# A change to a kernel

A Trainium2 kernel in raw Bass for eight cores. Each change is traced through the code before it is run; then its result is given, and at the end why.

## The reference

~~~python
import jax, jax.numpy as jnp
from jax import lax
D_MODEL = 4096
BATCH = 4
SEQ = 4096
DEPTH = 1
D_MIX = D_MODEL
W_A = D_MIX // 2
W_B = D_MIX - W_A
CONV_A = 3
CONV_B = 31
D_IN = 4 * W_A + 3 * W_B
SPLITS = (W_A, 2 * W_A, 3 * W_A, 4 * W_A, 4 * W_A + W_B, 4 * W_A + 2 * W_B)
EPS = 1e-6
def _rmsnorm(x, g):
    xf = x.astype(jnp.float32)
    y = xf * lax.rsqrt(jnp.mean(xf * xf, axis=-1, keepdims=True) + EPS)
    return (y * g.astype(jnp.float32)).astype(x.dtype)
def _layernorm(x, g, b):
    xf = x.astype(jnp.float32)
    mu = jnp.mean(xf, axis=-1, keepdims=True)
    xc = xf - mu
    var = jnp.mean(xc * xc, axis=-1, keepdims=True)
    y = xc * lax.rsqrt(var + EPS) * g.astype(jnp.float32) + b.astype(jnp.float32)
    return y.astype(x.dtype)
def _causal_depthwise_conv(u, w):
    k, ch = w.shape
    return lax.conv_general_dilated(
        u, w[:, None, :].astype(u.dtype),
        window_strides=(1,), padding=((k - 1, 0),),
        dimension_numbers=("NWC", "WIO", "NWC"),
        feature_group_count=ch)
def setup_inputs(seed: int = 0) -> dict:
    key = jax.random.key(seed)
    ks = jax.random.split(key, 14)
    f32 = jnp.float32
    x = jax.random.normal(ks[0], (BATCH, SEQ, D_MODEL), f32)
    c = jax.random.normal(ks[1], (BATCH, D_MODEL), f32)
    norm_g = 1.0 + 0.01 * jax.random.normal(ks[2], (DEPTH, D_MODEL), f32)
    w_ada = 0.5 * D_MODEL ** -0.5 * jax.random.normal(ks[3], (DEPTH, D_MODEL, 3 * D_MODEL), f32)
    b_ada = 0.01 * jax.random.normal(ks[4], (DEPTH, 3 * D_MODEL), f32)
    w_in = D_MODEL ** -0.5 * jax.random.normal(ks[5], (DEPTH, D_MODEL, D_IN), f32)
    conv_a_w = CONV_A ** -0.5 * jax.random.normal(ks[6], (DEPTH, CONV_A, W_A), f32)
    conv_b_w = CONV_B ** -0.5 * jax.random.normal(ks[7], (DEPTH, CONV_B, W_B), f32)
    conv_b_b = 0.01 * jax.random.normal(ks[8], (DEPTH, W_B), f32)
    ln_b_g = 1.0 + 0.01 * jax.random.normal(ks[9], (DEPTH, W_B), f32)
    ln_b_b = 0.01 * jax.random.normal(ks[10], (DEPTH, W_B), f32)
    w_out = D_MIX ** -0.5 * jax.random.normal(ks[11], (DEPTH, D_MIX, D_MODEL), f32)
    final_g = 1.0 + 0.01 * jax.random.normal(ks[12], (D_MODEL,), f32)
    return {"x": x, "c": c, "norm_g": norm_g, "w_ada": w_ada, "b_ada": b_ada,
            "w_in": w_in, "conv_a_w": conv_a_w, "conv_b_w": conv_b_w,
            "conv_b_b": conv_b_b, "ln_b_g": ln_b_g, "ln_b_b": ln_b_b,
            "w_out": w_out, "final_g": final_g}
def reference(x, c, norm_g, w_ada, b_ada, w_in, conv_a_w, conv_b_w, conv_b_b,
              ln_b_g, ln_b_b, w_out, final_g):
    c_act = jax.nn.silu(c)
    for l in range(DEPTH):
        mod = c_act @ w_ada[l] + b_ada[l]
        shift, scale, gate = jnp.split(mod, 3, axis=-1)
        h = _rmsnorm(x, norm_g[l]) * (1.0 + scale[:, None, :]) + shift[:, None, :]
        proj = jnp.einsum("bsd,de->bse", h, w_in[l])
        a_b, a_c, a_x, a_z, b_v, b_g, b_z = jnp.split(proj, SPLITS, axis=-1)
        y_a = a_b * _causal_depthwise_conv(a_c * a_x, conv_a_w[l]) * jax.nn.silu(a_z)
        u = b_v * jax.nn.sigmoid(b_g)
        u = _causal_depthwise_conv(u, conv_b_w[l]) + conv_b_b[l]
        y_b = jax.nn.silu(_layernorm(u, ln_b_g[l], ln_b_b[l])) * jax.nn.silu(b_z)
        y = jnp.concatenate([y_a, y_b], axis=-1)
        x = x + gate[:, None, :] * jnp.einsum("bse,ed->bsd", y, w_out[l])
    return _rmsnorm(x, final_g)
~~~

## The kernel

This version passes the check below. Parts that the changes do not touch are left out, as marked.

~~~python
from contextlib import ExitStack
import itertools
import numpy as np
import concourse.bass as bass
import concourse.mybir as mybir
from concourse.bass_utils import run_bass_kernel_spmd
F32 = mybir.dt.float32
BF16 = mybir.dt.bfloat16
ALU = mybir.AluOpType
AF = mybir.ActivationFunctionType
AX = mybir.AxisListType
EPS = 1e-6
CONV_A = 3
CONV_B = 31
HALO = 32
TAPS = 12
TH = 1024
T = 512
STEPS = 7
EARLY = 8
ROWS_AT = 12
W_EARLY = 4
SEGS = ("ab", "ac", "ax", "az", "bv", "bg", "bz")
def build_program(D, NTOK):
    KC = D // 128
    WA = D // 2
    CA = WA // 128
    NH = NTOK // TH
    NG = NTOK // T
    SEG = {sg: i * CA for i, sg in enumerate(SEGS)}
    NW = 3
    NADA = 3
    NSH = 4
    ACH = D // 2
    nc = bass.Bass("TRN2", target_bir_lowering=False, dynamic_dma_scratch_size=8192)
    def din(name, shape):
        return nc.dram_tensor(name, shape, F32, kind="ExternalInput").ap()
# ... lines 38 to 54 left out
    outT = nc.dram_tensor("outT", [KC, 128, NTOK], F32, kind="ExternalOutput").ap()
    zd = nc.dram_tensor("zd", [NH, CA, 128, TH], F32).ap()
    azd = nc.dram_tensor("azd", [NH, CA, 128, TH], F32).ap()
    vd = nc.dram_tensor("vd", [NH, CA, 128, TH], F32).ap()
    yd = nc.dram_tensor("yd", [KC, 128, NTOK], BF16).ap()
    woc = nc.dram_tensor("woc", [KC, 128, KC * 128], BF16).ap()
    loads, units, smalls = [], [], []
    last_unit, last_small, small_in = {}, {}, {}
    def load(what, c):
        loads.append((what, c))
        return len(loads) - 1
    def unit(ld, hf):
        units.append((loads[ld][0], loads[ld][1], hf, ld))
        last_unit[ld] = len(units) - 1
    def small(ld):
        smalls.append((loads[ld][0], loads[ld][1], ld))
        last_small[ld] = len(smalls) - 1
        small_in[len(units) - 1] = len(smalls) - 1
# ... lines 73 to 88 left out
    U_LAST = len(units)
    LN_UNIT = {1: (0, 0), 2: (0, 1)}
# ... lines 91 to 98 left out
    NU = len(units)
    NL = len(loads)
    NO = NG * KC
# ... lines 102 to 108 left out
    def conv_steps(n):
        return CONV_B + 3 if n % 2 == 0 else CONV_B
    ends = list(itertools.accumulate(conv_steps(n) for n in range(2 * CA)))
    plan, before, done = [], [], 0
# ... lines 113 to 126 left out
    with ExitStack() as st:
        def sb(name, shape, dt=F32):
            return st.enter_context(nc.sbuf_tensor(name, shape, dt))
        def sem(name):
            return st.enter_context(nc.semaphore(name))
        hx = sb("hx", [128, KC, TH])
        h16 = hx[:].bitcast(BF16)
        ws = [sb("ws%d" % i, [128, KC, 128], BF16) for i in range(NW)]
        ar = sb("ar", [128, 13384])
# ... lines 136 to 184 left out
        pr = [st.enter_context(nc.psum_tensor("pr%d" % i, [128, TH], F32)) for i in range(3)]
        pm = st.enter_context(nc.psum_tensor("pm", [128, TH], F32))
        def swc(sg, c):
            i = SEGS.index(sg)
            return sw[:, i, c:c + 1]
        def pms(k):
            return pm[:, (k % 2) * T:(k % 2) * T + HALO]
# ... lines 192 to 206 left out
        d_xr = [sem("d_xr%d" % i) for i in range(4)]
        d_out = [sem("d_out%d" % i) for i in range(KC)]
        p_u, p_h, p_o, p_rs, p_ss = (sem(n) for n in ("p_u", "p_h", "p_o", "p_rs", "p_ss"))
        a_c, a_hsq, a_sq0, a_rs = (sem(n) for n in ("a_c", "a_hsq", "a_sq0", "a_rs"))
# ... lines 211 to 218 left out
        v_s2, v_t2, v_ln, v_n, v_yb = (sem(n) for n in ("v_s2", "v_t2", "v_ln", "v_n", "v_yb"))
        v_ox, v_ss, v_so, v_fin = (sem(n) for n in ("v_ox", "v_ss", "v_so", "v_fin"))
        NCONST = 10
        def evac(u):
            sg, c, hf, ld = units[u]
            n = 2 * c + hf + 1
            if sg == "ln":
                return (a_mean, hf + 1) if c == 0 else (v_ln, 3 * hf + 1)
            return {"bg": (a_bt, n), "bv": (v_bv, n), "ac": (a_ac, n), "ax": (v_ax, n), "ab": (v_ab, n),
                    "bz": (a_raw, raw_no.get((sg, c, hf), 0) + 1),
                    "az": (a_raw, raw_no.get((sg, c, hf), 0) + 1)}[sg]
        def small_evac(k):
            sg, c, ld = smalls[k]
            return {"bg": (a_htb, 2 * c + 1), "bv": (v_hbv, 2 * c + 2), "ac": (a_hta, c + 1), "ax": (v_hax, 2 * c + 2),
                    "ab": (v_hab, c + 1), "az": (a_hz, c + 1), "bz": (a_hz, CA + c + 1),
                    "ga0": (a_hga, 2 * c + 1), "ga1": (a_hga, 2 * c + 2)}[sg]
# ... lines 235 to 238 left out
        def program_pe(e):
            def mean_rows(k, src, w):
                if k > 0:
                    e.wait_ge(v_rs, 2 * k - 1)
                for t in range(0, w, T):
                    n = min(T, w - t)
                    ins = e.matmul(pm[:, t:t + n], lhsT=ones[:], rhs=src[:, t:t + n], start=True, stop=True)
                ins.then_inc(p_rs, 1)
            def ln_sums(u):
                sg, which, hf, ld = units[u]
                e.wait_ge(*evac(u - 3))
                if hf == 0:
                    e.wait_ge(v_s2, 2 * CA)
                    src = (s1, s2)[which]
                else:
                    e.wait_ge(v_t2, 2 * CA)
                    src = (t1, t2)[which]
                for t in (0, T):
                    ins = e.matmul(pr[u % 3][:, t:t + T], lhsT=ones[:], rhs=src[:, t:t + T], start=True, stop=True)
                ins.then_inc(p_u, 1)
# ... lines 259 to 289 left out
            def row_sums(g):
                e.wait_ge(v_ss, (KC - 1) * (g + 1))
                e.wait_ge(*small_evac(len(smalls) - 1))
                e.wait_ge(*small_evac(len(smalls) - 2))
                if g >= 2:
                    e.wait_ge(v_so, 2 * (g - 2) + 1)
                e.matmul(pm[:, (g % 2) * T:(g % 2 + 1) * T], lhsT=ones[:], rhs=ss[g % 2], start=True,
                         stop=True).then_inc(p_ss, 1)
# ... lines 298 to 304 left out
            for kc in range(KC):
                e.wait_ge(v_h0, kc + 1)
                for s in range(3):
                    for t in (0, T):
                        ins = e.matmul(pr[s][:, t:t + T], lhsT=ws[s][:, kc, :], rhs=h16[:, kc, t:t + T],
                                       start=(kc == 0), stop=(kc == KC - 1))
                    if kc == KC - 1:
                        ins.then_inc(p_u, 1)
            for u in range(3, NU):
                if units[u][0] == "ln":
                    ln_sums(u)
                else:
                    product(u)
                if u == ROWS_AT:
                    e.wait_ge(v_x1, KC)
                    mean_rows(2, rs, TH)
            for o in range(NO):
                g, d = divmod(o, KC)
                if o < 6:
                    e.wait_ge(*evac(NU - 3 + o // 2))
                else:
                    e.wait_ge(v_ox, o - 5)
                i = NL + o
                e.wait_ge(d_w[i % NW], 16 * (i // NW + 1))
                b = 2 * ((NU + o // 2) % 3) + o % 2
                if o == 0:
                    e.wait_ge(d_ya, 64)
                elif d == 0 and g >= 2:
                    e.wait_ge(d_y[g % 2], 64)
                for kc in range(KC):
                    if o == 0 and kc >= CA:
                        e.wait_ge(v_yb, kc - CA + 1)
                    ins = e.matmul(pr[b // 2][:, (b % 2) * T:(b % 2 + 1) * T], lhsT=ws[i % NW][:, kc, :],
                                   rhs=h16[:, kc, (g % 2) * T:(g % 2 + 1) * T], start=(kc == 0), stop=(kc == KC - 1))
                ins.then_inc(p_o, 1)
                if d == 0 and g > 0:
                    row_sums(g - 1)
            row_sums(NG - 1)
        def program_act(e):
            def rsq(k, dst):
                e.wait_ge(v_rs, 2 * k + 1)
                e.activation(out=dst, in_=dst, func=AF.Sqrt).then_inc(a_rs, 1)
            def store_raw(r):
                sg, c, hf = raws[r]
                e.wait_ge(a_raw, r + 1)
                src = (zst3 if r >= RAW_P3 else zst)[r % 2]
                e.dma_start(out=(zd if sg == "bz" else azd)[hf, c], in_=src).then_inc(d_zs[r % 2], 16)
            def raw(r):
                u = unit_no[raws[r]]
                e.wait_ge(p_u, u + 1)
                if r >= 2:
                    e.wait_ge(d_zs[r % 2], 16 * (r // 2))
                else:
                    e.wait_ge(v_dot, 2 * KC)
                if r in (RAW_P3, RAW_P3 + 1):
                    e.wait_ge(v_conv, NH * CA)
                e.activation(out=(zst3 if r >= RAW_P3 else zst)[r % 2], in_=pr[u % 3][:], func=AF.Copy).then_inc(a_raw, 1)
                if r not in (0, RAW_P3):
                    store_raw(r - 1)
            def shift_part(sg, c, scale=1.0):
                k = small_no[(sg, c)]
                e.wait_ge(p_h, k + 1)
                return e.activation(out=swc(sg, c), in_=pms(k)[:, 1:2], func=AF.Copy, scale=scale)
            def gate_column(half, c):
                k = small_no[("ga%d" % half, c)]
                d = 2 * c + half
                e.wait_ge(p_h, k + 1)
                e.activation(out=mod[:, 2 * KC + d:2 * KC + d + 1], in_=pms(k)[:, 1:2], func=AF.Identity,
                             bias=bada_s[:, 2 * KC + d:2 * KC + d + 1]).then_inc(a_hga, 1)
            def ln_mean(hf):
                u = unit_no[("ln", 0, hf)]
                e.wait_ge(p_u, u + 1)
                if hf == 0:
                    e.wait_ge(v_s2, 2 * CA)
                else:
                    e.wait_ge(v_ln, 3)
                e.activation(out=mean, in_=pr[u % 3][:], func=AF.Copy, scale=1.0 / WA).then_inc(a_mean, 1)
            def ln_root(hf):
                e.wait_ge(v_ln, 3 * hf + 2)
                e.activation(out=lnr, in_=lnr, func=AF.Sqrt).then_inc(a_ln, 1)
            def ln_silu(hf, c):
                n = hf * CA + c
                m = CA + n
                e.wait_ge(d_zl[n % 2], 16 * (n // 2 + 1))
                e.wait_ge(a_hz, CA + c + 1)
                e.activation(out=act_r[n % 2], in_=act_r[n % 2], func=AF.Silu, bias=swc("bz", c)).then_inc(a_z, 1)
                e.wait_ge(v_n, n + 1)
                e.activation(out=vb[m % 2], in_=vb[m % 2], func=AF.Silu, scale=lng[:, c:c + 1],
                             bias=lnb[:, c:c + 1]).then_inc(a_s, 1)
            e.wait_ge(d_c, 16)
            e.activation(out=cbc, in_=cbc, func=AF.Silu).then_inc(a_c, 1)
            e.wait_ge(d_xh, 16)
            e.activation(out=sqh, in_=xh[:], func=AF.Square).then_inc(a_hsq, 1)
            for kc in range(KC):
                e.wait_ge(d_x0[kc // 2], 16)
                if kc == 0:
                    dst = rs
                else:
                    if kc >= 3:
                        e.wait_ge(v_acc, kc - 2)
                    if kc == 1:
                        e.wait_ge(v_hred, 1)
                    dst = xb[kc % 2]
                e.activation(out=dst, in_=hx[:, kc, :], func=AF.Square).then_inc(a_sq0, 1)
            e.wait_ge(d_const, 16 * NCONST)
            e.activation(out=cact[:], in_=c_s[:], func=AF.Silu).then_inc(a_c, 1)
            rsq(0, rsh[:])
            rsq(1, rs)
            for r in range(RAW_P3):
                raw(r)
                if unit_no[raws[r]] == ROWS_AT:
                    rsq(2, rs)
            store_raw(RAW_P3 - 1)
            for c in range(CA):
                shift_part("bg", c, 0.5).then_inc(a_sw, 1)
                e.wait_ge(a_sw, c + 1)
                k = small_no[("bg", c)]
                if c > 0:
                    e.wait_ge(v_hbv, 2 * c)
                e.activation(out=htb[:], in_=pms(k), func=AF.Tanh, scale=0.5, bias=swc("bg", c)).then_inc(a_htb, 1)
                e.wait_ge(a_htb, 2 * c + 1)
                e.activation(out=htb[:], in_=htb[:], func=AF.Identity, bias=ones[:, 0:1]).then_inc(a_htb, 1)
                for hf in range(NH):
                    n = 2 * c + hf
                    u = unit_no[("bg", c, hf)]
                    e.wait_ge(p_u, u + 1)
                    if n >= 2:
                        e.wait_ge(v_ya, n - 1)
                    else:
                        e.wait_ge(v_sdot, 4 * KC)
                    e.activation(out=act_r[hf], in_=pr[u % 3][:], func=AF.Tanh, scale=0.5,
                                 bias=swc("bg", c)).then_inc(a_bt, 1)
                    e.wait_ge(a_bt, n + 1)
                    e.activation(out=act_r[hf], in_=act_r[hf], func=AF.Identity, bias=ones[:, 0:1]).then_inc(a_bg, 1)
                gate_column(0, c)
                gate_column(1, c)
                shift_part("ac", c).then_inc(a_sac, 1)
                e.wait_ge(a_sac, c + 1)
                k = small_no[("ac", c)]
                if c > 0:
                    e.wait_ge(v_hax, 2 * c)
                e.activation(out=hta[:], in_=pms(k), func=AF.Identity, bias=swc("ac", c)).then_inc(a_hta, 1)
                for hf in range(NH):
                    n = 2 * c + hf
                    u = unit_no[("ac", c, hf)]
                    e.wait_ge(p_u, u + 1)
                    e.wait_ge(v_bv, n + 1)
                    e.activation(out=act_r[hf], in_=pr[u % 3][:], func=AF.Identity, bias=swc("ac", c)).then_inc(a_ac, 1)
                shift_part("az", c).then_inc(a_hz, 1)
                e.wait_ge(a_hz, c + 1)
                for hf in range(NH):
                    e.wait_ge(d_az[hf], 16 * (c + 1))
                    e.activation(out=act_r[hf], in_=act_r[hf], func=AF.Silu, bias=swc("az", c)).then_inc(a_az, 1)
            for c in range(CA):
                shift_part("bz", c).then_inc(a_hz, 1)
                raw(RAW_P3 + c)
                if c == 1:
                    ln_mean(0)
                if c == 2:
                    ln_root(0)
                for j in fin_at.get(c, ()):
                    ln_silu(0, j)
            store_raw(len(raws) - 1)
            ln_mean(1)
            ln_root(1)
            def row_root(g):
                e.wait_ge(v_so, 2 * g + 1)
                e.activation(out=rstdo, in_=rstdo, func=AF.Sqrt).then_inc(a_so, 1)
            for o in range(NO):
                g, d = divmod(o, KC)
                if d == 0 and g > 0:
                    row_root(g - 1)
                e.wait_ge(v_ox, o + 1)
                if d == 0:
                    if g >= 2:
                        e.wait_ge(p_ss, g - 1)
                    else:
                        e.wait_ge(v_t2, 2 * CA)
                    dst = ss[g % 2]
                else:
                    k = g * (KC - 1) + d - 1
                    if k >= 2:
                        e.wait_ge(v_ss, k - 1)
                    else:
                        e.wait_ge(p_u, NU)
                    dst = osq[k % 2]
                e.activation(out=dst, in_=hx[:, d, T:2 * T], func=AF.Square).then_inc(a_osq, 1)
                if o in fin_out:
                    ln_silu(1, fin_out[o])
            row_root(NG - 1)
        def program_dve(e):
            own = [0]
            def step(ins):
                own[0] += 1
                ins.then_inc(v_s, 1)
            def after():
                e.wait_ge(v_s, own[0])
            def rstd(k, dst, src):
                e.wait_ge(p_rs, k + 1)
                e.tensor_scalar(out=dst, in0=src, scalar1=1.0 / D, scalar2=EPS, op0=ALU.mult,
                                op1=ALU.add).then_inc(v_rs, 1)
                e.wait_ge(a_rs, k + 1)
                e.reciprocal(out=dst, in_=dst).then_inc(v_rs, 1)
            def conv():
                for n in range(2 * CA):
                    c, hf = divmod(n, 2)
                    u, v = ub[hf], vb[hf]
                    wt = [wB[:, c * CONV_B + k:c * CONV_B + k + 1] for k in range(CONV_B)]
                    e.wait_ge(v_bv, n + 1)
                    if n >= 2:
                        e.wait_ge(d_vs[hf], 16 * c)
                    else:
                        e.wait_ge(d_zs[hf], 16 * (RAW_P3 // 2))
                    after()
                    step(e.tensor_scalar(out=v, in0=u[:, 0:TH], scalar1=wt[0], scalar2=bB[:, c:c + 1], op0=ALU.mult,
                                         op1=ALU.add))
                    yield
                    for k in range(1, CONV_B):
                        after()
                        ins = e.scalar_tensor_tensor(out=v, in0=u[:, k:k + TH], scalar=wt[k], in1=v, op0=ALU.mult,
                                                     op1=ALU.add)
                        if k == CONV_B - 1:
                            ins.then_inc(v_conv, 1)
                        else:
                            step(ins)
                        yield
                    if hf == 1:
                        continue
                    e.wait_ge(v_conv, n + 1)
                    if c == 0:
                        e.tensor_copy(out=s1, in_=v).then_inc(v_s2, 1)
                        yield
                        e.tensor_tensor(out=s2, in0=v, in1=v, op=ALU.mult).then_inc(v_s2, 1)
                        yield
                    else:
                        e.wait_ge(v_s2, 2 * c)
                        e.tensor_tensor(out=s1, in0=s1, in1=v, op=ALU.add).then_inc(v_s2, 1)
                        yield
                        step(e.tensor_tensor(out=vsq, in0=v, in1=v, op=ALU.mult))
                        yield
                        after()
                        e.tensor_tensor(out=s2, in0=s2, in1=vsq, op=ALU.add).then_inc(v_s2, 1)
                    yield
            gen = conv()
            place = [0]
            def taps():
                for _ in range(plan[place[0]]):
                    next(gen, None)
                place[0] += 1
            def ln_add(c):
                v = vb[c % 2]
                e.wait_ge(d_vl[c % 2], 16 * (c // 2 + 1))
                if c == 0:
                    e.wait_ge(v_ya, NH * CA)
                    e.tensor_copy(out=t1, in_=v).then_inc(v_t2, 1)
                    e.tensor_tensor(out=t2, in0=v, in1=v, op=ALU.mult).then_inc(v_t2, 1)
                else:
                    e.wait_ge(v_t2, 2 * c)
                    step(e.tensor_tensor(out=tsq, in0=v, in1=v, op=ALU.mult))
                    e.tensor_tensor(out=t1, in0=t1, in1=v, op=ALU.add).then_inc(v_t2, 1)
                    after()
                    e.tensor_tensor(out=t2, in0=t2, in1=tsq, op=ALU.add).then_inc(v_t2, 1)
            def ln_final(hf):
                u = unit_no[("ln", 1, hf)]
                e.wait_ge(a_mean, hf + 1)
                e.wait_ge(p_u, u + 1)
                if hf == 1:
                    e.wait_ge(v_yb, CA)
                step(e.tensor_tensor(out=lnm, in0=mean, in1=mean, op=ALU.mult))
                after()
                e.scalar_tensor_tensor(out=lnr, in0=pr[u % 3][:], scalar=1.0 / WA, in1=lnm, op0=ALU.mult,
                                       op1=ALU.subtract).then_inc(v_ln, 1)
                e.wait_ge(v_ln, 3 * hf + 1)
                e.tensor_scalar(out=lnr, in0=lnr, scalar1=EPS, scalar2=None, op0=ALU.add).then_inc(v_ln, 1)
                e.wait_ge(a_ln, hf + 1)
                step(e.reciprocal(out=lnr, in_=lnr))
                after()
                e.scalar_tensor_tensor(out=lnm, in0=mean, scalar=-1.0, in1=lnr, op0=ALU.mult,
                                       op1=ALU.mult).then_inc(v_ln, 1)
            def ln_norm(hf, c):
                n = hf * CA + c
                m = CA + n
                v = vb[m % 2]
                e.wait_ge(d_vl[m % 2], 16 * (m // 2 + 1))
                e.wait_ge(v_ln, 3 * hf + 3)
                step(e.tensor_tensor(out=v, in0=v, in1=lnr, op=ALU.mult))
                after()
                e.tensor_tensor(out=v, in0=v, in1=lnm, op=ALU.add).then_inc(v_n, 1)
            def ln_out(hf, c):
                n = hf * CA + c
                m = CA + n
                e.wait_ge(a_s, n + 1)
                e.wait_ge(a_z, n + 1)
                if hf == 0:
                    dst = h16[:, CA + c, 0:TH]
                    e.wait_ge(p_u, U_LAST)
                else:
                    dst = ybf[c % 2]
                    e.wait_ge(d_ys[c % 2], 16 * (CA + c // 2))
                e.tensor_tensor(out=dst, in0=vb[m % 2], in1=act_r[n % 2], op=ALU.mult).then_inc(v_yb, 1)
            e.memset(ones[:], 1.0).then_inc(v_init, 1)
            e.wait_ge(d_const, 16 * NCONST)
            step(e.tensor_scalar(out=wB[:], in0=wB[:], scalar1=0.5, scalar2=None, op0=ALU.mult))
            e.wait_ge(a_hsq, 1)
            e.tensor_reduce(out=rsh[:], in_=sqh_tok, axis=AX.X, op=ALU.add).then_inc(v_hred, 1)
            e.wait_ge(a_sq0, 1)
            for kc in range(1, KC):
                e.wait_ge(a_sq0, kc + 1)
                if kc > 1:
                    e.wait_ge(v_acc, kc - 1)
                e.tensor_tensor(out=rs, in0=rs, in1=xb[kc % 2], op=ALU.add).then_inc(v_acc, 1)
            rstd(0, rsh[:], pm[:, 0:HALO])
            rstd(1, rs, pm[:])
            e.wait_ge(v_rs, 4)
            e.wait_ge(a_c, 1)
            kc = 0
            m = 0
            for gi, gn in enumerate(groups):
                for j in range(kc, kc + gn):
                    for part in range(2):
                        e.wait_ge(d_ada[m % NADA], 16 * (m // NADA + 1))
                        e.scalar_tensor_tensor(out=adab[m % NADA], in0=adab[m % NADA], scalar=1.0,
                                               in1=cbc[:, part * ACH:(part + 1) * ACH], op0=ALU.mult, op1=ALU.mult,
                                               accum_out=acs[:, part, j:j + 1]).then_inc(v_dot, 1)
                        m += 1
                e.wait_ge(v_dot, m)
                cols = slice(KC + kc, KC + kc + gn)
                step(e.tensor_tensor(out=mod[:, cols], in0=acs[:, 0, kc:kc + gn], in1=acs[:, 1, kc:kc + gn], op=ALU.add))
                after()
                e.tensor_tensor(out=mod[:, cols], in0=mod[:, cols], in1=bada_s[:, cols], op=ALU.add).then_inc(v_mod, 1)
                e.wait_ge(v_mod, 2 * gi + 1)
                e.scalar_tensor_tensor(out=gs[:, kc:kc + gn], in0=mod[:, cols], scalar=1.0, in1=ngp[:, kc:kc + gn],
                                       op0=ALU.add, op1=ALU.mult).then_inc(v_mod, 1)
                e.wait_ge(v_mod, 2 * gi + 2)
                for j in range(kc, kc + gn):
                    e.scalar_tensor_tensor(out=h16[:, j, 0:TH], in0=hx[:, j, :], scalar=gs[:, j:j + 1], in1=rs,
                                           op0=ALU.mult, op1=ALU.mult).then_inc(v_h0, 1)
                    e.scalar_tensor_tensor(out=hh[:, j, 0:HALO], in0=xh[:, j, :], scalar=gs[:, j:j + 1], in1=rsh[:],
                                           op0=ALU.mult, op1=ALU.mult).then_inc(v_hh, 1)
                kc += gn
            def shift_dot(m):
                j, part = divmod(m, 4)
                e.wait_ge(d_sh[m % NSH], 16 * (m // NSH + 1))
                e.scalar_tensor_tensor(out=shb[m % NSH], in0=shb[m % NSH], scalar=1.0,
                                       in1=cbc[:, part * TH:(part + 1) * TH], op0=ALU.mult, op1=ALU.mult,
                                       accum_out=ach[:, part, j:j + 1]).then_inc(v_sdot, 1)
            for j in range(KC):
                e.wait_ge(d_x[j % 2], 16 * (j // 2 + 1))
                if j == 0:
                    e.wait_ge(v_h0, KC)
                    e.tensor_tensor(out=rs, in0=xb[0], in1=xb[0], op=ALU.mult).then_inc(v_x1, 1)
                else:
                    step(e.tensor_tensor(out=xb[j % 2], in0=xb[j % 2], in1=xb[j % 2], op=ALU.mult))
                    after()
                    e.wait_ge(v_x1, j)
                    e.tensor_tensor(out=rs, in0=rs, in1=xb[j % 2], op=ALU.add).then_inc(v_x1, 1)
            e.wait_ge(v_x1, KC)
            m = 0
            while m < EARLY:
                shift_dot(m)
                m += 1
            rstd(2, rs, pm[:])
            e.wait_ge(v_rs, 6)
            for j in range(KC):
                e.wait_ge(d_x[j % 2], 16 * (KC // 2 + j // 2 + 1))
                e.scalar_tensor_tensor(out=h16[:, j, TH:2 * TH], in0=xb[j % 2], scalar=gs[:, j:j + 1], in1=rs,
                                       op0=ALU.mult, op1=ALU.mult).then_inc(v_h1, 1)
            while m < 4 * KC:
                shift_dot(m)
                m += 1
# ... lines 675 to 780 left out
            def row_rstd(g):
                e.wait_ge(p_ss, g + 1)
                if g == 0:
                    e.wait_ge(p_u, NU)
                e.tensor_scalar(out=rstdo, in0=pm[:, (g % 2) * T:(g % 2 + 1) * T], scalar1=1.0 / D, scalar2=EPS,
                                op0=ALU.mult, op1=ALU.add).then_inc(v_so, 1)
                e.wait_ge(a_so, g + 1)
                e.reciprocal(out=rstdo, in_=rstdo).then_inc(v_so, 1)
                e.wait_ge(v_so, 2 * g + 2)
            def final(g, d):
                e.scalar_tensor_tensor(out=hx[:, d, T:2 * T], in0=hx[:, d, T:2 * T], scalar=fgp[:, d:d + 1], in1=rstdo,
                                       op0=ALU.mult, op1=ALU.mult).then_inc(v_fin, 1)
            def square_sum(g, d):
                if d == 0:
                    return
                k = g * (KC - 1) + d - 1
                e.wait_ge(a_osq, g * KC + d + 1)
                if d > 1:
                    e.wait_ge(v_ss, k)
                e.tensor_tensor(out=ss[g % 2], in0=ss[g % 2], in1=osq[k % 2], op=ALU.add).then_inc(v_ss, 1)
            e.wait_ge(a_hga, 2 * CA)
            for g in range(NG):
# ... lines 803 to 808 left out
                for d in range(KC):
                    o = g * KC + d
                    b = 2 * ((NU + o // 2) % 3) + o % 2
                    e.wait_ge(p_o, o + 1)
                    e.wait_ge(d_xr[o % 4], 16 * (o // 4 + 1))
                    if g > 0:
                        e.wait_ge(d_out[d], 16 * g)
                    e.scalar_tensor_tensor(out=hx[:, d, T:2 * T], in0=pr[b // 2][:, (b % 2) * T:(b % 2 + 1) * T],
                                           scalar=mod[:, 2 * KC + d:2 * KC + d + 1], in1=xres[o % 4], op0=ALU.mult,
                                           op1=ALU.add).then_inc(v_ox, 1)
                    if d > 0:
                        square_sum(g, d - 1)
                    if o in fin_out:
                        j = fin_out[o]
                        ln_norm(1, j)
                        if j > 0:
                            ln_out(1, j - 1)
                    if o == max(fin_out) + 2:
                        ln_out(1, CA - 1)
                    if g > 0:
                        for _ in range(2):
                            if done < KC:
                                final(g - 1, done)
                                done += 1
                square_sum(g, KC - 1)
            row_rstd(NG - 1)
            for d in range(KC):
                final(NG - 1, d)
        def program_pool(e):
            for i in range(NL + NO):
                b = i % NW
                if i == 0:
                    e.wait_ge(v_dot, W_EARLY)
                if i >= NW:
                    old = i - NW
                    if old >= NL:
                        e.wait_ge(p_o, old - NL + 1)
                    elif old in last_unit:
                        e.wait_ge(p_u, last_unit[old] + 1)
                    else:
                        e.wait_ge(p_h, last_small[old] + 1)
                if i < NL:
                    sg, c = loads[i]
                    if sg in ("ga0", "ga1"):
                        src = wgate[2 * c + (sg == "ga1")]
                    else:
                        src = win[SEG[sg] + c]
                    e.dma_start(out=ws[b][:], in_=src.rearrange("p (k m) -> p k m", k=KC)).then_inc(d_w[b], 16)
                    if sg in ("bv", "ab"):
                        d = 2 * c + (sg == "ab")
                        e.dma_start(out=woc[d], in_=wout[d]).then_inc(d_woc, 16)
                else:
                    if i == NL:
                        e.wait_ge(d_woc, 16 * KC)
                    d = (i - NL) % KC
                    e.dma_start(out=ws[b][:], in_=woc[d].rearrange("p (k m) -> p k m", k=KC)).then_inc(d_w[b], 16)
        def program_sp(e):
            def load_sum(c):
                if c >= 2:
                    e.wait_ge(v_t2, 2 * (c - 1))
                else:
                    e.wait_ge(d_vs[c], 16 * CA)
                    e.wait_ge(v_s2, 2 * CA)
                e.dma_start(out=vb[c % 2], in_=vd[1, c]).then_inc(d_vl[c % 2], 16)
            def load_norm(hf, c):
                n = hf * CA + c
                m = CA + n
                if n >= 2:
                    e.wait_ge(v_yb, n - 1)
                else:
                    e.wait_ge(v_t2, 2 * (CA - 1 + c))
                    e.wait_ge(v_ya, NH * CA)
                e.dma_start(out=vb[m % 2], in_=vd[hf, c]).then_inc(d_vl[m % 2], 16)
                if hf == 1:
                    for i in range(2):
                        e.wait_ge(d_zs[i], 16 * (len(raws) // 2))
                e.dma_start(out=act_r[n % 2], in_=zd[hf, c]).then_inc(d_zl[n % 2], 16)
            def store_y(what, c, hf):
                if what == "A":
                    e.wait_ge(v_ya, 2 * c + hf + 1)
                    row, b = c, hf
                else:
                    e.wait_ge(v_yb, hf * CA + c + 1)
                    row, b = CA + c, c % 2
                e.dma_start(out=yd[row, :, hf * TH:(hf + 1) * TH], in_=ybf[b]).then_inc(d_ys[b], 16)
            stored_v = [0]
            def store_v_until(steps):
                while stored_v[0] < 2 * CA and ends[stored_v[0]] <= steps:
                    c, hf = divmod(stored_v[0], 2)
                    e.wait_ge(v_conv, stored_v[0] + 1)
                    e.dma_start(out=vd[hf, c], in_=vb[hf]).then_inc(d_vs[hf], 16)
                    stored_v[0] += 1
            def load_y(g):
                for q in range(4):
                    k = KC // 4
                    e.dma_start(out=h16[:, q * k:(q + 1) * k, (g % 2) * T:(g % 2 + 1) * T],
                                in_=yd[q * k:(q + 1) * k, :, g * T:(g + 1) * T].rearrange("k p t -> p k t")
                                ).then_inc(d_y[g % 2], 16)
            e.dma_start(out=cbc, in_=c_bc).then_inc(d_c, 16)
            for dst, src in ((bada_s, bada), (ngp, ngp_d), (fgp, fgp_d), (wA, wA_d), (wB, wB_d), (bB, bB_d),
                             (lng, lng_d), (lnb, lnb_d), (hm, hm_d), (c_s, c_pp)):
                e.dma_start(out=dst[:], in_=src).then_inc(d_const, 16)
            e.dma_start(out=xh[:], in_=xTh).then_inc(d_xh, 16)
            for q in range(KC // 2):
                e.dma_start(out=hx[:, 2 * q:2 * q + 2, :],
                            in_=xT[2 * q:2 * q + 2, :, 0:TH].rearrange("k p t -> p k t")).then_inc(d_x0[q], 16)
            m = 0
            for j in range(KC):
                for part in range(2):
                    if m >= NADA:
                        e.wait_ge(v_dot, m - NADA + 1)
                    e.dma_start(out=adab[m % NADA],
                                in_=wada[KC + j, :, part * ACH:(part + 1) * ACH]).then_inc(d_ada[m % NADA], 16)
                    m += 1
            def load_x1(again, j):
                if again:
                    if j < 2:
                        e.wait_ge(v_x1, KC - 1 + j)
                    else:
                        e.wait_ge(v_h1, j - 1)
                else:
                    if j < 2:
                        e.wait_ge(v_acc, KC - 1)
                    else:
                        e.wait_ge(v_x1, j - 1)
                e.dma_start(out=xb[j % 2], in_=xT[j, :, TH:2 * TH]).then_inc(d_x[j % 2], 16)
            def load_shift(m):
                j, part = divmod(m, 4)
                if m >= NSH:
                    e.wait_ge(v_sdot, m - NSH + 1)
                else:
                    e.wait_ge(v_dot, 2 * KC)
                e.dma_start(out=shb[m % NSH], in_=wada[j, :, part * TH:(part + 1) * TH]).then_inc(d_sh[m % NSH], 16)
            for j in range(KC):
                load_x1(False, j)
            for m in range(EARLY):
                load_shift(m)
            for j in range(KC):
                load_x1(True, j)
            for m in range(EARLY, 4 * KC):
                load_shift(m)
            for c in range(CA):
                store_v_until(before[10 * c])
                store_v_until(before[10 * c + 3])
                for hf in range(NH):
                    e.wait_ge(v_ax, 2 * c + hf + 1)
                    r = raw_no[("az", c, hf)]
                    e.wait_ge(d_zs[r % 2], 16 * (r // 2 + 1))
                    e.dma_start(out=act_r[hf], in_=azd[hf, c]).then_inc(d_az[hf], 16)
                    store_v_until(before[10 * c + 6 + hf])
                for hf in range(NH):
                    store_y("A", c, hf)
            store_v_until(ends[-1])
            for i in range(2):
                e.wait_ge(d_ys[i], 16 * CA)
            e.wait_ge(p_u, U_LAST)
            for q in range(4):
                k = CA // 4
                e.dma_start(out=h16[:, q * k:(q + 1) * k, 0:TH],
                            in_=yd[q * k:(q + 1) * k, :, 0:TH].rearrange("k p t -> p k t")).then_inc(d_ya, 16)
            for c in range(CA):
                for j in sum_at.get(c, ()):
                    load_sum(j)
                for j in fin_at.get(c, ()):
                    load_norm(0, j)
            def store_out(q):
                g, d = divmod(q, KC)
                e.wait_ge(v_fin, q + 1)
                e.dma_start(out=outT[d, :, g * T:(g + 1) * T], in_=hx[:, d, T:2 * T]).then_inc(d_out[d], 16)
            stored = 0
            for o in range(NO):
                g, d = divmod(o, KC)
                if o >= 4:
                    e.wait_ge(v_ox, o - 3)
                else:
                    for i in range(2):
                        e.wait_ge(d_zs[i], 16 * (len(raws) // 2))
                e.dma_start(out=xres[o % 4], in_=xT[d, :, g * T:(g + 1) * T]).then_inc(d_xr[o % 4], 16)
                if o - 1 in fin_out:
                    j = fin_out[o - 1]
                    load_norm(1, j)
                    if j >= 2:
                        store_y("B", j - 2, 1)
                if o == max(fin_out) + 5:
                    store_y("B", CA - 2, 1)
                    store_y("B", CA - 1, 1)
                if d == 12 and g in (1, 2):
                    e.wait_ge(p_o, g * KC)
                    for i in range(2):
                        e.wait_ge(d_ys[i], 16 * (CA + CA // 2))
                    load_y(g + 1)
                if g > 0:
                    for _ in range(8 if d == 0 else 2):
                        if stored < g * KC:
                            store_out(stored)
                            stored += 1
            while stored < NO:
                store_out(stored)
                stored += 1
            for d in range(KC):
                e.wait_ge(d_out[d], 16 * NG)
        with nc.Block() as block:
            block.tensor(program_pe)
            block.scalar(program_act)
            block.vector(program_dve)
            block.gpsimd(program_pool)
            block.sync(program_sp)
    return nc
def make_in_maps(x, c, norm_g, w_ada, b_ada, w_in, conv_a_w, conv_b_w, conv_b_b, ln_b_g, ln_b_b, w_out,
                 final_g, n_cores):
    B, SEQ, D = x.shape
    per_b = n_cores // B
    NTOK = SEQ // per_b
    KC = D // 128
    WA = D // 2
    CA = WA // 128
    f32 = np.float32
    def pp(v, n):
        return np.ascontiguousarray(np.asarray(v, f32).reshape(n, 128).T)
    def tiles(w, n):
        return np.ascontiguousarray(np.asarray(w, f32).reshape(KC, 128, n, 128).transpose(2, 1, 0, 3)
                                    .reshape(n, 128, KC * 128))
    w_ada0 = np.asarray(w_ada[0], f32)
    shared = {
        "wadaT": np.ascontiguousarray(w_ada0[:, :2 * D].T).reshape(2 * KC, 128, D),
        "wgate_r": tiles(w_ada0[:, 2 * D:], KC),
        "bada_pp": pp(b_ada[0], 3 * KC),
        "win_r": tiles(w_in[0], 7 * CA),
        "wout_r": tiles(w_out[0], KC),
        "ng_pp": pp(norm_g[0], KC),
        "fg_pp": pp(final_g, KC),
        "wA_pp": np.ascontiguousarray(np.asarray(conv_a_w[0], f32).reshape(CONV_A, CA, 128).transpose(2, 1, 0)
                                      .reshape(128, CA * CONV_A)),
        "wB_pp": np.ascontiguousarray(np.asarray(conv_b_w[0], f32).reshape(CONV_B, CA, 128).transpose(2, 1, 0)
                                      .reshape(128, CA * CONV_B)),
        "bB_pp": pp(conv_b_b[0], CA), "lng_pp": pp(ln_b_g[0], CA), "lnb_pp": pp(ln_b_b[0], CA),
    }
    in_maps = []
    for core in range(n_cores):
        b, half = divmod(core, per_b)
        s0 = half * NTOK
        xs = np.asarray(x[b, s0:s0 + NTOK, :], f32)
        if s0 >= HALO:
            xh = np.asarray(x[b, s0 - HALO:s0, :], f32)
            mask = 1.0
        else:
            xh = np.zeros((HALO, D), f32)
            mask = 0.0
        m = dict(shared)
        m["xT"] = np.ascontiguousarray(xs.T).reshape(KC, 128, NTOK)
        m["xTh"] = np.ascontiguousarray(xh.T.reshape(KC, 128, HALO).transpose(1, 0, 2))
        m["c_bc"] = np.ascontiguousarray(np.broadcast_to(np.asarray(c[b], f32)[None, :], (128, D)))
        m["c_pp"] = pp(c[b], KC)
        m["hmask"] = np.full((128, 1), mask, f32)
        in_maps.append(m)
    return in_maps, NTOK
_CACHE = {}
def kernel(x, c, norm_g, w_ada, b_ada, w_in, conv_a_w, conv_b_w, conv_b_b, ln_b_g, ln_b_b, w_out, final_g,
           n_cores=8):
    x = np.asarray(x)
    B, SEQ, D = x.shape
    in_maps, NTOK = make_in_maps(x, np.asarray(c), np.asarray(norm_g), np.asarray(w_ada), np.asarray(b_ada),
                                 np.asarray(w_in), np.asarray(conv_a_w), np.asarray(conv_b_w),
                                 np.asarray(conv_b_b), np.asarray(ln_b_g), np.asarray(ln_b_b),
                                 np.asarray(w_out), np.asarray(final_g), n_cores)
    key = (D, NTOK)
    if key not in _CACHE:
        _CACHE[key] = build_program(D, NTOK)
    nc = _CACHE[key]
    res = run_bass_kernel_spmd(nc, in_maps, core_ids=list(range(n_cores)))
    per_b = n_cores // B
    out = np.empty((B, SEQ, D), np.float32)
    for core in range(n_cores):
        b, half = divmod(core, per_b)
        out[b, half * NTOK:(half + 1) * NTOK, :] = res.results[core]["outT"].reshape(D, NTOK).T
    return out
~~~

## The check

Each version is built for the chip and then run in the instruction-level simulator with its race detector on. The run must end, and the outputs must be finite and agree with the reference within bounds. A version can fail by a data race, a semaphore race, a deadlock, NaN or inf, wrong values, a read of memory that it has not written, or a refusal by the build. The simulator fills memory that was never written with NaN and refuses most reads of bytes that still belong to an earlier tile.

## Change 1, to the kernel above

~~~diff
--- before.py
+++ after.py
@@ -467,13 +467,21 @@
             store_raw(len(raws) - 1)
             ln_mean(1)
             ln_root(1)
+            def store_out(q):
+                g, d = divmod(q, KC)
+                e.wait_ge(v_fin, q + 1)
+                e.dma_start(out=outT[d, :, g * T:(g + 1) * T], in_=hx[:, d, T:2 * T]).then_inc(d_out[d], 16)
             def row_root(g):
                 e.wait_ge(v_so, 2 * g + 1)
                 e.activation(out=rstdo, in_=rstdo, func=AF.Sqrt).then_inc(a_so, 1)
+            stored = 0
             for o in range(NO):
                 g, d = divmod(o, KC)
                 if d == 0 and g > 0:
                     row_root(g - 1)
+                    for _ in range(6):
+                        store_out(stored)
+                        stored += 1
                 e.wait_ge(v_ox, o + 1)
                 if d == 0:
                     if g >= 2:
@@ -491,7 +499,15 @@
                 e.activation(out=dst, in_=hx[:, d, T:2 * T], func=AF.Square).then_inc(a_osq, 1)
                 if o in fin_out:
                     ln_silu(1, fin_out[o])
+                if g > 0:
+                    for _ in range(2):
+                        if stored < g * KC:
+                            store_out(stored)
+                            stored += 1
             row_root(NG - 1)
+            while stored < NO:
+                store_out(stored)
+                stored += 1
         def program_dve(e):
             own = [0]
             def step(ins):
@@ -971,11 +987,6 @@
                     load_sum(j)
                 for j in fin_at.get(c, ()):
                     load_norm(0, j)
-            def store_out(q):
-                g, d = divmod(q, KC)
-                e.wait_ge(v_fin, q + 1)
-                e.dma_start(out=outT[d, :, g * T:(g + 1) * T], in_=hx[:, d, T:2 * T]).then_inc(d_out[d], 16)
-            stored = 0
             for o in range(NO):
                 g, d = divmod(o, KC)
                 if o >= 4:
@@ -997,14 +1008,6 @@
                     for i in range(2):
                         e.wait_ge(d_ys[i], 16 * (CA + CA // 2))
                     load_y(g + 1)
-                if g > 0:
-                    for _ in range(8 if d == 0 else 2):
-                        if stored < g * KC:
-                            store_out(stored)
-                            stored += 1
-            while stored < NO:
-                store_out(stored)
-                stored += 1
             for d in range(KC):
                 e.wait_ge(d_out[d], 16 * NG)
         with nc.Block() as block:
~~~

### Trace

1. Hunks in order.
   - ACT: `store_out(q)` is defined. It waits on `v_fin`, reads `hx[:, d, T:2 * T]`, writes `outT` and increments `d_out[d]`.
   - ACT loop: six stores follow `row_root(g - 1)` at `d == 0`, `g > 0`.
   - ACT loop end: up to two stores per trip, capped at `g * KC`; the remainder follows `row_root(NG - 1)`.
   - SP: `store_out`, `stored`, the 8/2 stores per trip and the tail are removed; the final `d_out` waits stay.

2. Names and counts. KC=32, NTOK=2048, NG=4, NO=128. `stored = 0` sits in the body of `program_act`, and no nested function assigns it. SP keeps no use of either name. For g=1, six stores make 6; trip d brings 8+2d, so d=12 reaches 32 and the cap holds it. At g=2 the stores start at 32 and end at 64; g=3 ends at 96. The tail does 96..127. Every q is issued once, in order.

3. Operands. The DMA goes SBUF to DRAM, fp32 to fp32, from ACT. The Trainium skill's DMA page allows plain copies issued from ACT on HWDGE, and `store_raw` already uses that path. Shapes are [128,512] on both sides.

4. Can a store read `hx` before `final`, or be overwritten? `e.wait_ge(v_fin, q + 1)` precedes each issue. DVE's next write of the column follows `e.wait_ge(d_out[d], 16 * g)`. One store per group feeds `d_out[d]`, and its next increment lies behind a later `final`, so 16·g has one meaning. DMA completion order between columns is immaterial, since each d has its own semaphore. ACT's `Square` only reads those bytes.

5. Does the store overlap `load_y`? `h16[..., 0:2T]` covers bytes 0–2047 of each 4096-byte column; `hx[..., T:2T]` covers 2048–4095. They are disjoint.

6. Can ACT block on `v_fin` while DVE blocks on ACT? Finals done before DVE's d loop fall in left-out lines; call the count P. In the passing version SP at o=g·KC needed `v_fin` 8 into the group before loading `xres` for o+1, and DVE's trip d=1 waits on that `d_xr`. By then DVE has P+2 finals at most, so the passing run needs P ≥ 6.

7. Start of g=1: ACT runs `row_root(0)` before the six stores. DVE's `row_rstd(0)` needs `a_so` 1, which that root supplies, and p_ss 1, from `row_sums(0)` on PE after product 32. That product needs `v_ox` 27 and the row sums need `v_ss` 31, from group 0. Six finals then release the six stores, with `v_fin` 6.

8. Trip d of ACT ends after stores up to 8+2d. DVE first needs the following ACT square, of d+1, in `square_sum(g, d + 1)` during its trip d+2. By then it has P+2(d+2) ≥ 2d+10 finals, above 8+2d. For d=0: 10 against 8. For d=10: min(32, 30) against 28. For d=12 and later both are capped at 32, reached by DVE no later than its trip 12.

9. DVE trip d needs store d of the previous group. Before ACT's wait on `v_ox` for trip d, 6+2d stores are issued (capped at 32), so d is included: trip 0 has 0..5, trip 13 has all. No cycle through `d_out`.

10. If some `fin_out` trips fall in g=1, `ln_out(1, j - 1)` on DVE waits for `a_s` from an earlier ACT trip, k ≥ 1 back. That silu follows at most 6+2(d−k) stores; DVE has P+2d finals before its own two at trip d, enough. `ln_silu` waits on `v_n`, which `ln_norm` gives earlier in the same DVE trip, before finals. Its loads come from SP, which no longer waits on `v_fin`.

11. Which protections left SP with the stores? Only `v_fin` waits went. `xres` reuse keeps `v_ox` o−3. `load_y` keeps `p_o` g·KC and `d_ys` 16·24, so its early issue for g=2 overwrites only half 0, finished by PE. `load_norm(1, j)` keeps `v_yb`, and `store_y` its own wait. SP runs earlier, nothing more.

12. Tail: `row_root(3)` precedes the last 32 stores, and DVE's last `row_rstd(3)` needs just that root. SP's closing `d_out[d]` waits for 64 are met by four stores each.

13. Weighing: no ordering was lost and no value altered. The riskiest access is ACT's blocking on `v_fin` at `d == 0`, which could starve `a_osq`; step 6 bounds P at six or more, and placing `row_root(g - 1)` first closes the loop. The forecast is a pass, with leftover doubt for the hidden DVE lines.

Verdict before the run: it passes the check (chance of passing: 92 in 100).

### Result

The version passed the check.

## Why change 1 passed

A near version deadlocked:

~~~text
DeadlockException: Deadlock detected!
simulate(): machine quiescent with 5 timeline(s) still parked — deadlock:
  Core 0: DVE waits for ACT, ACT waits for DVE.
  Core 0: DVE is stuck at I-30915 (EventSemaphore, just before kernel.py:829): d_out0 (Sem151) is 0 and must be >= 16. ACT I-25560 (DMACopy, kernel.py:473) would add 16, but comes 4 instructions after I-25556, where ACT is stuck; 3 more instructions would add to it.
  Core 0: ACT is stuck at I-25556 (EventSemaphore, just before kernel.py:496): v_ox (Sem235) is 32 and must be >= 33. DVE I-30916 (TensorScalarPtr, kernel.py:829) would add 1, but comes 1 instruction after I-30915, where DVE is stuck; 95 more instructions would add to it.
[cut]
~~~

From that version to this one:

~~~diff
--- before.py
+++ after.py
@@ -480,4 +480,7 @@
                 if d == 0 and g > 0:
                     row_root(g - 1)
+                    for _ in range(6):
+                        store_out(stored)
+                        stored += 1
                 e.wait_ge(v_ox, o + 1)
                 if d == 0:
@@ -498,6 +501,6 @@
                     ln_silu(1, fin_out[o])
                 if g > 0:
-                    for _ in range(6 if d == 0 else 2):
-                        if stored < g * KC - (0 if d == KC - 1 else 2):
+                    for _ in range(2):
+                        if stored < g * KC:
                             store_out(stored)
                             stored += 1
~~~

The change moves the output stores onto ACT, which also waits on DVE. In every group after the first, DVE's trip d waits `e.wait_ge(d_out[d], 16 * g)` before it raises `v_ox`, and ACT waits `e.wait_ge(v_ox, o + 1)` before its square. If the store of column 0 stands after that wait, each engine waits for the other.

The near version placed its first stores at the end of the trip. Its message names the pair: DVE stuck with `d_out0` 0 of 16, ACT at `v_ox` 32 of 33, and the DMA that would add 16 four instructions after ACT's wait.

The six stores now follow `row_root(g - 1)` and precede the `v_ox` wait, so stores 0 to 5 are queued first. Before its `v_ox` wait of trip d ACT has issued 6+2d of the group's stores (capped at 32), so column d is always included. `row_root` must also come first, since the finals that raise `v_fin` need `a_so`.

The second hunk matters as well. By the code, the old cap held the stores at 30 until `d == KC - 1`, while DVE's trip 30 needs `d_out[30]`: a later deadlock, not run. The cap `stored < g * KC` removes it.

The rule comes from the code and the message: an engine's stream runs in order, so a signal behind a blocked wait never comes.

On a chip. No chip run of this version is shown, and a pass in the simulator leaves that open.

The trace in hindsight. Step 9 decided it: 6+2d stores precede ACT's `v_ox` wait of trip d, so store d is always issued; step 7 adds that the root precedes them. The counts in steps 2, 6, 8 and 9 recount correctly, P ≥ 6 included.

Step 12 is false in "needs just that root": `row_rstd(3)` also waits `p_ss` 4, which PE's `row_sums(NG - 1)` gives, so nothing depended on the error.

Steps 6 to 8 and 10 rest on left-out DVE lines, where the placing of `row_rstd(g - 1)` and the count P are inferred from the passing version. The run settles that doubt: no wait starved.

To carry over. When stores move to an engine that also waits on the engine needing their completion, check for each trip that the store whose semaphore the other engine awaits is issued before this engine's own wait on it, the first trip of a group and the cap at its end included.
